# A change to a kernel

A Trainium2 kernel in raw Bass. Each change is traced through the code before it is run; then its result is given, and at the end why.

## The inputs

From the reference program:

~~~python
D_MODEL = 1024
BATCH = 1
SEQ = 512
DEPTH = 4
N_MIXERS = 3
EXPAND = 2
D_INNER = EXPAND * D_MODEL
POOL_WINDOWS = (2, 4, 8, 16)
N_POOL_GROUPS = len(POOL_WINDOWS)
POOL_GROUP = D_INNER // N_POOL_GROUPS
CONV_WIDTH = 3
N_HEADS = 16
QK_NOPE_DIM = 128
QK_ROPE_DIM = 64
V_HEAD_DIM = D_INNER // N_HEADS
Q_LORA_RANK = 384
KV_LORA_RANK = 256
MLA_IN_DIM = Q_LORA_RANK + KV_LORA_RANK + QK_ROPE_DIM + D_INNER
ATTN_SCALE = (QK_NOPE_DIM + QK_ROPE_DIM) ** -0.5
ROPE_BASE = 10000.0
Q_BLOCK = 128
NORM_EPS = 1e-6
MAX_POS_OFFSET = 1024
N_POOL = (DEPTH + 2) // 3
N_CONV = (DEPTH + 1) // 3
N_MLA = DEPTH // 3
DEPTH_2 = 2
CHUNK = 64
EPS = 1e-6
ROPE_THETA = 10000.0
SB_HEAD_DIM = 64
SB_WIDTH = D_MODEL // 2
SB_HEADS = SB_WIDTH // SB_HEAD_DIM
DF_HEAD_DIM = 64
DF_WIDTH = D_MODEL - SB_WIDTH
DF_HEADS = DF_WIDTH // (2 * DF_HEAD_DIM)
MIX_WIDTH = SB_WIDTH + DF_WIDTH
PROJ_WIDTH = 3 * SB_WIDTH + 3 * DF_WIDTH
D_FF = 4 * D_MODEL
_drawn_inputs = setup_inputs
def setup_inputs(seed=0):
    out = dict(first_inputs(seed))
    for name, value in second_inputs(seed + 1).items():
        if name != "x":
            out[name + "_2"] = value
    return out
def setup_inputs(seed=0):
    import zlib
    import numpy as np
    out = dict(_drawn_inputs(seed))
    spreads = {}
    factors = {'pool_scale': 3.173,
     'mla_norm': 8.0,
     'mla_q_norm': 8.0,
     'mla_kv_norm': 8.0,
     'attn_norm_2': 4.046,
     'subln_norm_2': 7.638,
     'lam_q2_2': 8.0,
     'mlp_norm_2': 3.677,
     'final_norm_2': 2.827}
    for name, (base, spread) in spreads.items():
        noise = np.random.default_rng([zlib.crc32(name.encode()), seed]).standard_normal(out[name].shape)
        drawn = base * np.exp(spread * noise) if base else spread * noise
        out[name] = __import__('jax').numpy.asarray(drawn.astype(out[name].dtype))
    for name, factor in factors.items():
        out[name] = (out[name] * factor).astype(out[name].dtype)
    return out
~~~

## The kernel

This version passes the check below. Parts that the changes do not touch are left out, as marked.

~~~python
import math
from contextlib import ExitStack
import numpy as np
import concourse.bass as bass
from concourse import mybir
F32 = mybir.dt.float32
F32R = mybir.dt.float32r
I32 = mybir.dt.int32
ALU = mybir.AluOpType
ACT = mybir.ActivationFunctionType
AXX = mybir.AxisListType.X
S = 512
# ... lines 13 to 25 left out
MLA_SCALE = 192.0**-0.5
# ... lines 27 to 36 left out
C_ID, C_ONE, C_TRI, C_CAUS, C_CHUNK, C_STRICT, C_INV, C_CNT, C_SGN, C_EPS = (
    0, 128, 256, 384, 512, 640, 768, 769, 769 + 64, 769 + 65)
NCONST = 769 + 66
class Queues:
# ... lines 41 to 53 left out
    def put(self, eng, method, *a, w=(), inc=True, sem=None, **kw):
        need = {}
        for s, v in self.flat(w):
            need[s] = max(need.get(s, 0), v)
        waits = []
        for s, v in need.items():
            if self.seen[eng].get(s, 0) < v:
                self.seen[eng][s] = v
                waits.append((self.sems[s], v))
        step = 16 if sem is not None else 1
        name = sem if sem is not None else eng
        if inc:
            self.count[name] += step
        self.lists[eng].append((waits, method, a, kw, (self.sems[name], step) if inc else None))
        return (name, self.count[name])
    def run(self, eng, handle):
        for waits, method, a, kw, inc in self.lists[eng]:
# ... lines 71 to 73 left out
            if inc:
                ins.then_inc(*inc)
class Slot:
    def __init__(self, ap):
        self.ap = ap
        self.ready = []
        self.free = []
def program(nc, D, out, stages=99):
    ctx = ExitStack()
    with ctx:
        def sb(name, cols, dt=F32, parts=128):
            return ctx.enter_context(nc.sbuf_tensor(name, [parts, cols], dt))
        x = [Slot(sb(f"x{i}", S)) for i in range(8)]
        XH = [Slot(sb(f"xh{i}", S, F32R)) for i in range(8)]
        XL = [Slot(sb(f"xl{i}", S, F32R)) for i in range(8)]
        YH = [Slot(sb(f"yh{i}", S, F32R)) for i in range(8)]
        YL = [Slot(sb(f"yl{i}", S, F32R)) for i in range(8)]
        G = [Slot(sb(f"g{i}", S, F32R)) for i in range(20)]
        SETS = [[Slot(sb(f"s1{i}", 1280)), Slot(sb(f"s2{i}", 1280)), Slot(sb(f"pth{i}", 1280, F32R)),
# ... lines 93 to 103 left out
        ACC = Slot(sb("acc", S))
        COS = Slot(sb("cos", S))
        SIN = Slot(sb("sin", S))
# ... lines 107 to 110 left out
        small = sb("small", 64)
        PS = [Slot(ctx.enter_context(nc.psum_tensor(f"ps{i}", [128, S], F32))) for i in range(8)]
        names = ["pe", "act", "dve", "pool", "c0", "out", "rope", "cos", "sin", "lam", "fn"] + [f"raw{i}" for i in range(NRAW)] + \
                [f"in{i}" for i in range(4)]
        q = Queues({n: ctx.enter_context(nc.semaphore(f"s_{n}")) for n in names})
        put = q.put
        V, A, P, PE = nc.vector, nc.scalar, nc.gpsimd, nc.tensor
        def f(ap):
            return ap.bitcast(F32)
        ident = const[:, C_ID:C_ID + 128]
        ones = const[:, C_ONE:C_ONE + 128]
        m_caus = const[:, C_CAUS:C_CAUS + 128]
        m_chunk = const[:, C_CHUNK:C_CHUNK + 128]
        m_strict = const[:, C_STRICT:C_STRICT + 128]
        eps = const[:, C_EPS:C_EPS + 1]
# ... lines 126 to 131 stand in the diff
            return b
        def temp():
            t = T[rings["t"] % 4]
            rings["t"] += 1
            return t
        held_back = []
        def flush():
            work = held_back[:]
            held_back.clear()
            for g in work:
                g()
        units = []
        wstate = {"emitted": 0, "used": 0}
        def emit_unit(n):
            src, ncol, dup = units[n]
            r, h, l = raw[n % NRAW], WH[n % NSPLIT], WL[n % NSPLIT]
            landed = put("sp", nc.sync.dma_start, r.ap[:, 0:ncol], src, w=r.free, sem=f"raw{n % NRAW}")
            if not dup:
                th = put("act", A.activation, h.ap[:, 0:ncol], r.ap[:, 0:ncol], ACT.Copy, w=[landed, h.free])
                tl = put("dve", V.tensor_tensor, l.ap[:, 0:ncol], r.ap[:, 0:ncol], f(h.ap[:, 0:ncol]),
                         ALU.subtract, w=[landed, th, l.free])
            else:
# ... lines 154 to 156 left out
                for d in range(2):
                    th = put("act", A.activation, hv[:, :, d, :], rv, ACT.Copy, w=[landed, h.free])
                    tl = put("dve", V.tensor_tensor, lv[:, :, d, :], rv, f(hv[:, :, d, :]),
# ... lines 160 to 162 left out
        def prefetch():
# ... lines 164 to 176 left out
        def mm3(o, lh, ll, rh, rl, start, stop, w=(), inc=False):
            mm(o, lh, rh, start, False, w=w)
            mm(o, lh, rl, False, False)
            return mm(o, ll, rh, False, stop, inc=inc)
        def gemm8(act_h, act_l, after=None):
            u = take_unit()
            b = bank()
            for k in range(8):
                c = slice(k * 128, k * 128 + 128)
                tok = mm3(b.ap[:, :], u[0].ap[:, c], u[1].ap[:, c], act_h[k].ap[:, :], act_l[k].ap[:, :],
                          k == 0, k == 7,
                          w=[act_h[k].ready, act_l[k].ready] + ([u[0].ready, u[1].ready, b.free] if k == 0 else []),
                          inc=(k == 7))
# ... lines 190 to 195 left out
        def split(h, l, src, w, cols=slice(0, S), rows=slice(0, 128)):
            th = put("act", A.activation, h.ap[rows, cols], src, ACT.Copy, w=[w, h.free])
            tl = put("dve", V.tensor_tensor, l.ap[rows, cols], src, f(h.ap[rows, cols]), ALU.subtract,
                     w=[w, th, l.free])
            h.ready, l.ready = [th], [tl]
            return th, tl
        def square_in(src, w, first):
            t = temp()
            ts = put("act", A.activation, t.ap[:, 0:S], src, ACT.Square, w=[w, t.free])
            if first:
                ta = put("pool", P.tensor_copy, ACC.ap[:, :], t.ap[:, 0:S], w=[ts, ACC.free])
            else:
                ta = put("pool", P.tensor_tensor, ACC.ap[:, :], ACC.ap[:, :], t.ap[:, 0:S], ALU.add,
                         w=[ts, ACC.ready])
            t.free = [ta]
            ACC.ready = [ta]
            return ts
        def rstd(dst, n, w=()):
# ... lines 214 to 224 stand in the diff
        def rstd_rows(col):
            b = bank()
            for i in range(4):
# ... lines 228 to 237 stand in the diff
            ts = square_in(x[m].ap[:, :], w, m == 0)
            g = vcol(gain, gi)
            th = put("act", A.activation, XH[m].ap[:, :], x[m].ap[:, :], ACT.Copy, scale=g, w=[w, XH[m].free])
            tl = put("dve", V.scalar_tensor_tensor, XL[m].ap[:, :], x[m].ap[:, :], g, f(XH[m].ap[:, :]),
                     ALU.mult, ALU.subtract, w=[w, th, XL[m].free])
            XH[m].ready, XL[m].ready = [th], [tl]
            x[m].free = [ts, th, tl]
        def add_out(m, b, done):
            t = put("dve", V.tensor_tensor, x[m].ap[:, :], b.ap[:, :], x[m].ap[:, :], ALU.add,
# ... lines 247 to 253 left out
        def job(specs, body):
            jobs.append((specs, body))
        def out_proj(wt, rb, done):
            for m in range(8):
                def body(m=m):
                    b = gemm8(YH, YL)
# ... lines 260 to 265 left out
        def mul_r(dst, cols, b, w=()):
# ... lines 267 to 271 left out
        c_ready = [put("sp", nc.sync.dma_start, const[:, :], D["const"], sem="c0"),
                   put("sp", nc.sync.dma_start, vec[:, :], D["vec"], sem="c0")]
# ... lines 274 to 277 left out
        def load_x():
            for tb in range(4):
                s = tok_in[tb % 2]
                ld = put("sp", nc.sync.dma_start, s.ap[:, 0:1024], D["x"][tb * 128:tb * 128 + 128, :],
                         w=s.free, sem=f"in{tb}")
# ... lines 283 to 419 left out
        def rotate(src, w, h, l):
# ... lines 421 to 431 left out
            def last():
                t1.free = [split(h, l, t1.ap[:, 0:S], tc)]
# ... lines 434 to 444 left out
        def softmax_exp(blocks, scale, base, tn):
            te = []
            for i, (b, n, dst, c0) in enumerate(blocks):
                te.append(put("act", A.activation, dst.ap[:, c0:c0 + n], b.ap[:, 0:n], ACT.Exp,
                              bias=small[:, base + 4 + i:base + 5 + i], scale=scale,
                              accum_out=small[:, base + 8 + i:base + 9 + i], w=[tn, dst.free]))
                b.free = [te[-1]]
            return te
# ... lines 453 to 456 left out
        OFF = [0, 128, 384, 768]
        KOFF = [0, 512, 896, 1152]
        def turn_probs(src, PTH, PTL):
            fr_h, fr_l = PTH.free, PTL.free
            for kbs in ((0,), (1,), (2, 3)):
                b = bank()
                c = 0
                for kb in kbs:
                    for qb in range(kb, 4):
                        last = kb == kbs[-1] and qb == 3
                        tok = put("pe", PE.transpose, b.ap[:, c:c + 128],
                                  src.ap[:, OFF[qb] + kb * 128:OFF[qb] + kb * 128 + 128], ident,
                                  w=[src.ready, b.free], inc=last)
                        c += 128
                k0 = KOFF[kbs[0]]
                th, tl = split(PTH, PTL, b.ap[:, 0:c], tok, cols=slice(k0, k0 + c))
                b.free = [th, tl]
            PTH.ready, PTL.ready = [th], [tl]
            src.free = [tok]
        def mla_layer(done):
            w_lat, w_z, w_kv, w_out = D["mla_lat"], D["mla_z"], D["mla_kv"], D["mla_out"]
            w_qe, w_qo = D["mla_qe"], D["mla_qo"]
            QH, QL_, KVH, KVL, KRH, KRL = G[0:3], G[3:6], G[6:8], G[8:10], G[10], G[11]
            qh, ql, kh, kl, rh, rl, vh, vl = G[12:20]
            X1, X2 = SETS[1][0:2]
            QF = [Slot(X1.ap[:, 0:S]), Slot(X1.ap[:, S:2 * S]), Slot(X2.ap[:, 0:S])]
            Z3 = [Slot(S2.ap[:, 0:S]), Slot(S2.ap[:, S:2 * S]), Slot(X2.ap[:, S:2 * S])]
# ... lines 484 to 490 stand in the diff
                ang = T[0].ap[:, 0:S]
                t = put("dve", V.tensor_copy, ang, pi_, w=[ld, T[0].free])
                t = put("dve", V.tensor_scalar, ang, ang, const[:, C_INV:C_INV + 1], None, ALU.mult, w=[t])
                for dst, turn, back in ((SIN, 0.0, 0.0), (COS, 0.25, math.pi / 2)):
                    k = T[1].ap[:, 0:S]
                    r = dst.ap[:, :]
                    t = put("dve", V.tensor_scalar, k, ang, 1.0 / TWO_PI, turn, ALU.mult, ALU.add, w=[t, T[1].free])
                    t = put("dve", V.tensor_scalar, k, k, MAGIC, None, ALU.add, w=[t])
                    t = put("dve", V.tensor_scalar, k, k, MAGIC, None, ALU.subtract, w=[t])
                    t = put("dve", V.scalar_tensor_tensor, r, k, -C1, ang, ALU.mult, ALU.add, w=[t])
                    t = put("dve", V.scalar_tensor_tensor, r, k, -C2, r, ALU.mult, ALU.add, w=[t])
                    t = put("dve", V.scalar_tensor_tensor, r, k, -C3, r, ALU.mult, ALU.add, w=[t])
                    if back:
                        t = put("dve", V.tensor_scalar, r, r, back, None, ALU.add, w=[t])
                    t = put("dve", V.tensor_scalar, r, r, PI_LO, -PI_LO, ALU.min, ALU.max, w=[t])
                    t = put("act", A.activation, r, r, ACT.Sin, w=[t])
                    if dst is SIN:
                        t = put("dve", V.tensor_scalar, r, r, const[:, C_SGN:C_SGN + 1], None, ALU.mult, w=[t])
# ... lines 509 to 515 stand in the diff
                for c in range(n):
                    a = QF[c].ap[:, 0:S]
                    t = put("dve", V.tensor_tensor, a, a, rq.ap[:, 0:S], ALU.mult, w=[QF[c].ready, rq.ready])
                    th = put("act", A.activation, H[c].ap[:, :], a, ACT.Copy, scale=vcol(nm, c),
                             w=[t, H[c].free])
                    tl = put("dve", V.scalar_tensor_tensor, L[c].ap[:, :], a, vcol(nm, c), f(H[c].ap[:, :]),
                             ALU.mult, ALU.subtract, w=[t, th, L[c].free])
                    H[c].ready, L[c].ready = [th], [tl]
                    QF[c].free = [th, tl]
                rq.free = [t]
            def lat_body(i):
# ... lines 527 to 532 left out
                t = mul_r(QF[j], slice(0, S), b)
                square_in(QF[j].ap[:, 0:S], t, j == 0)
            for i in range(5):
                job([(w_lat[:, i * 1024:(i + 1) * 1024], 1024, False)], lambda i=i: lat_body(i))
            def kr_body():
# ... lines 538 to 540 left out
                tk = mul_r(t, slice(0, S), b)
# ... lines 542 to 546 left out
            def qk_body(h):
# ... lines 548 to 550 left out
                if not e:
                    b = bank()
                    for k in range(3):
                        c = slice(k * 256 + 128, k * 256 + 256)
                        tok = mm3(b.ap[:, :], u[0].ap[:, c], u[1].ap[:, c], QH[k].ap[:, :], QL_[k].ap[:, :],
                                  k == 0, k == 2, w=[u[0].ready, u[1].ready, b.free, QH[k].ready, QL_[k].ready],
                                  inc=(k == 2))
# ... lines 558 to 605 left out
                def last():
                    tr = softmax_sums(blocks, 16, te)
                    pr.ready = [put("dve", V.tensor_scalar, pr.ap[:, c0:c0 + n], pr.ap[:, c0:c0 + n],
                                    small[:, 28 + i:29 + i], None, ALU.mult, w=[te, tr])
                                for i, (b, n, _, c0) in enumerate(blocks)]
# ... lines 611 to 618 left out
            def pv(h):
# ... lines 620 to 633 left out
                def last():
                    t.free = [split(YH[h % 8], YL[h % 8], t.ap[:, 0:S], ty)]
                    for s in SETS[1]:
                        s.free = [ty, tok]
                    S2.free = [ty]
# ... lines 639 to 643 left out
            for h in range(16):
                job([], lambda h=h: scores(h))
                if h < 15:
# ... lines 647 to 657 left out
                    job(qk_specs(h + 1), body2)
                else:
                    job([], lambda: (flush(), turn_probs(pr, PTH, PTL), pv(15), flush()))
                if h % 8 == 7:
                    job([], flush)
# ... lines 663 to 670 left out
                x[m].ready = [t]
                x[m].free = []
                if m == 0:
                    ACC.free = ACC.free + [R.ready]
                finish_x(m, t, "attn_norm0", m)
# ... lines 676 to 684 stand in the diff
                t = temp()
                ld = put("sp", nc.sync.dma_start, t.ap[:, 0:256], D["lam"][l], w=[t.free], sem="lam")
                a = t.ap[:, 0:256].rearrange("p (a b c) -> p a b c", a=2, b=2)
                tt = put("dve", V.tensor_tensor, t.ap[:, 256:384].rearrange("p (a c) -> p a c", a=2),
                         a[:, :, 0, :], a[:, :, 1, :], ALU.mult, w=[ld])
                tt = put("dve", V.tensor_reduce, small[:, 56:58],
                         t.ap[:, 256:384].rearrange("p (a c) -> p a c", a=2), AXX, ALU.add, w=[tt])
                t.free = [tt]
                tt = put("act", A.activation, small[:, 58:60], small[:, 56:58], ACT.Exp, w=[tt])
                tt = put("dve", V.scalar_tensor_tensor, LAM, small[:, 58:59], linit, small[:, 59:60],
                         ALU.add, ALU.subtract, w=[tt])
# ... lines 696 to 700 left out
            job([], scalars)
            def v_bodies(which):
                def body():
                    bs = [bank() for _ in range(4)]
                    for u4 in range(4):
                        u = take_unit()
                        for tb in range(4):
                            for kk in range(2):
                                k = 2 * u4 + kk
                                c = slice(kk * 512, kk * 512 + 512)
                                tc = slice(tb * 128, tb * 128 + 128)
                                tok = mm3(bs[tb].ap[:, :], XH[k].ap[:, tc], XL[k].ap[:, tc], u[0].ap[:, c],
                                          u[1].ap[:, c], k == 0, k == 7,
                                          w=[bs[tb].free, u[0].ready, u[1].ready, XH[k].ready, XL[k].ready],
                                          inc=(k == 7 or (tb == 3 and kk == 1)))
                            if u4 == 3:
                                bs[tb].ready = [tok]
                        give_unit(u, tok)
                        if which == 0 and u4 == 3:
                            rstd(R, 1024)
                            st["rt"] = rstd_rows(0)
                    for s in XH + XL:
                        s.free = [tok]
                    VH, VL = VS[which]
                    for tb in range(4):
                        rt = small[:, tb:tb + 1]
                        b = bs[tb]
                        th = put("act", A.activation, VH[tb].ap[:, :], b.ap[:, :], ACT.Copy, scale=rt,
                                 w=[b.ready, st["rt"], VH[tb].free])
                        tl = put("dve", V.scalar_tensor_tensor, VL[tb].ap[:, :], b.ap[:, :], rt,
                                 f(VH[tb].ap[:, :]), ALU.mult, ALU.subtract,
                                 w=[b.ready, st["rt"], th, VL[tb].free])
                        b.free = [th, tl]
# ... lines 734 to 740 stand in the diff
                    tk = mul_r(t, slice(0, S), b)
                    t.free = [rotate(t.ap[:, 0:S], tk, h, l_)]
# ... lines 743 to 749 stand in the diff
                A1, A2, PH, PL = SETS[e]
                qh, ql, kh, kl = QK[p % 2]
                rr = slice(64 * e, 64 * e + 64)
                free1, free2 = A1.free, A2.free
                PH.seg = {}
                A2.seg = {}
                work = []
                for kbs, k0, n in reversed(GR):
                    b = bank()
                    for kb in kbs:
                        o = b.ap[:, KOFF[kb] - k0:KOFF[kb] - k0 + 512 - 128 * kb]
                        kc, qc = slice(kb * 128, kb * 128 + 128), slice(kb * 128, 512)
                        tok = mm3(o, kh.ap[rr, kc], kl.ap[rr, kc], qh.ap[rr, qc], ql.ap[rr, qc], True, True,
                                  w=[b.free, kh.ready, kl.ready, qh.ready, ql.ready], inc=(kb == kbs[-1]))
                    work.append((kbs, k0, n, b, tok))
                for s in (qh, ql, kh, kl):
                    s.free = [tok]
                part = []
# ... lines 768 to 797 stand in the diff
                A1, A2, PH, PL = SETS[h % 2]
                work = []
                for kbs, k0, n in reversed(GR):
                    b = bank()
                    for kb in reversed(kbs):
                        for jb in range(kb, 4):
                            lhs = trir if jb == kb else onesr
                            c0 = KOFF[kb] - k0
                            o = b.ap[:, c0 + 128 * (jb - kb):c0 + 512 - 128 * kb]
                            c = slice(KOFF[jb], KOFF[jb] + 512 - 128 * jb)
                            mm(o, lhs[:, :], PH.ap[:, c], jb == kb, False,
                               w=[PH.seg[jb], b.free, onesr_ready, trir_ready])
                            tok = mm(o, lhs[:, :], PL.ap[:, c], False, jb == 3,
                                     inc=(jb == 3 and kb == kbs[0]))
                    work.append((kbs, k0, n, b, tok))
                PH.free, PL.free = [tok], [tok]
# ... lines 814 to 820 stand in the diff
                    t = put("act", A.activation, a, a, ACT.Exp, w=[t])
                    for kb in kbs:
# ... lines 823 to 831 stand in the diff
                    c = slice(KOFF[kb], KOFF[kb] + 512 - 128 * kb)
                    tok = mm3(b.ap[:, kb * 128:512], VH[kb].ap[:, col], VL[kb].ap[:, col], PH.ap[:, c],
                              PL.ap[:, c], kb == 0, kb == 3,
                              w=[b.free, PH.ready, PL.ready, VH[kb].ready, VL[kb].ready], inc=(kb == 3))
                for s in [PH, PL] + VH + VL:
                    s.free = [tok]
                return b, tok
            def sb_pv(h):
                p, e = h // 2, h % 2
                rr = slice(64 * e, 64 * e + 64)
                b, tok = pv(h, slice(p * 128, p * 128 + 128), SETS[e][2], SETS[e][3], *VS[0])
                b.free = [split(YH[p], YL[p], b.ap[rr, :], tok, rows=rr)]
            def df_scores(h):
                GA, GB = SETS[h % 2][0:2]
# ... lines 846 to 863 stand in the diff
                    GA.ready = []
                    for blocks, base, te in todo:
                        tr = softmax_sums(blocks, base, te)
                        rc1 = small[:, base + 13:base + 16:2]
                        tm = put("dve", V.tensor_scalar, rc1, rc1, LAM, -1.0, ALU.mult, ALU.mult,
                                 w=[tr, st["lam"]])
                        t0 = [put("dve", V.tensor_scalar, GA.ap[:, c0:c0 + n], GA.ap[:, c0:c0 + n],
                                  small[:, base + 12 + i:base + 13 + i], None, ALU.mult, w=[te, tr])
                              for i, (b, n, _, c0) in enumerate(blocks) if i % 2 == 0]
                        for i in (1, 3):
                            _, n, _, c0 = blocks[i]
                            t = put("dve", V.scalar_tensor_tensor, GA.ap[:, c0:c0 + n], GB.ap[:, c0:c0 + n],
                                    small[:, base + 12 + i:base + 13 + i], GA.ap[:, c0:c0 + n],
                                    ALU.mult, ALU.add, w=[tm, t0])
                            GA.ready = GA.ready + [t]
                    GB.free = [t]
                held_back.append(last)
            def df_turn(h):
                turn_probs(SETS[h % 2][0], SETS[h % 2][2], SETS[h % 2][3])
            def df_pv(h):
                b, tok = pv(h, slice(h * 128, h * 128 + 128), SETS[h % 2][2], SETS[h % 2][3], *VS[1])
                t = put("act", A.activation, OB.ap[:, :], b.ap[:, :], ACT.Copy, w=[tok, OB.free])
                b.free = [t]
                square_in(OB.ap[:, :], t, True)
                OB.ready = [t]
            def df_norm(h):
                rs = temp()
                rstd(rs, 128)
                ty = put("dve", V.scalar_tensor_tensor, OB.ap[:, :], OB.ap[:, :], GS, rs.ap[:, 0:S],
                         ALU.mult, ALU.mult, w=[OB.ready, ACC.free, rs.ready, st["lam"]])
# ... lines 894 to 900 stand in the diff
                return [(w_qk[0, 8 + h], 1024, False)], lambda: proj(DQK[h][0], DQK[h][1], True)
            def dfk(h):
                return [(w_qk[0, 12 + h], 1024, False)], lambda: proj(DQK[h][2], DQK[h][3], True)
            def steps(*fs):
                job([], lambda: [g() for g in fs])
            def flushed():
                job([], flush)
            def wo_half(half, u, done):
                def body():
                    un = take_unit()
                    for m in (2 * u, 2 * u + 1):
                        b = bank()
                        for k in range(4):
                            c = slice(k * 256 + (m % 2) * 128, k * 256 + (m % 2) * 128 + 128)
                            yh, yl = YH[4 * half + k], YL[4 * half + k]
                            tok = mm3(b.ap[:, :], un[0].ap[:, c], un[1].ap[:, c], yh.ap[:, :], yl.ap[:, :],
                                      k == 0, k == 3, w=[yh.ready, yl.ready, un[0].ready, un[1].ready, b.free],
                                      inc=(k == 3))
                        b.ready = [tok]
                        for k in range(4):
                            YH[4 * half + k].free = [tok]
# ... lines 922 to 961 stand in the diff
                b = gemm8(XH, XL)
                if qd == 0 and i == 0:
                    rstd(R, 1024)
                t = temp()
# ... lines 966 to 969 left out
                ty = put("pool", P.tensor_tensor, a, a, a, ALU.mult, w=[tr])
                t.free = [split(YH[i], YL[i], a, ty)]
            for qd in range(4):
                for i in range(8):
                    job([(w1[0, qd * 8 + i], 1024, False)], lambda qd=qd, i=i: ff_body(qd, i))
                out_proj(w2, qd, done if qd == 3 else None)
        out_toks = []
        def final_out():
            gt = S1
            ldg = put("sp", nc.sync.dma_start, gt.ap[:, 0:1024], D["fn2"], w=S1.free, sem="fn")
            for tb in range(4):
                o = [raw[tb].ap[:, 0:S], raw[tb].ap[:, S:2 * S]]
                accs = []
                for half in range(2):
# ... lines 984 to 989 left out
                    ta = put("act", A.activation, S2.ap[:, 0:S], b.ap[:, :], ACT.Square,
# ... lines 991 to 997 left out
                t = put("act", A.activation, small[:, c + 4:c + 5], small[:, c:c + 1], ACT.Sqrt, bias=eps,
                        scale=1.0 / 1024, w=[t])
                t = put("dve", V.reciprocal, small[:, c + 8:c + 9], small[:, c + 4:c + 5], w=[t])
                for half in range(2):
                    t2 = put("dve", V.scalar_tensor_tensor, o[half], o[half], small[:, c + 8:c + 9],
                             gt.ap[:, half * 512:half * 512 + 512], ALU.mult, ALU.mult, w=[t, ldg])
                    out_toks.append(put("sp", nc.sync.dma_start,
                                        out[0, tb * 128:tb * 128 + 128, half * 512:half * 512 + 512], o[half],
                                        w=[t2], sem="out"))
        def final_raw():
            for tb in range(4):
                for m in range(8):
                    out_toks.append(put("sp", nc.sync.dma_start, out[0, tb * 128:tb * 128 + 128, m * 128:m * 128 + 128],
                                        x[m].ap[:, tb * 128:tb * 128 + 128], w=[x[m].ready], sem="out"))
# ... lines 1012 to 1036 left out
        for specs, _ in jobs:
            units.extend(specs)
        for _, body in jobs:
# ... lines 1040 to 1162 left out
~~~

## The check

Each version is built for the chip and then run in the instruction-level simulator with its race detector on. The run must end, and the outputs must be finite and agree with the reference within bounds. A version can fail by a data race, a semaphore race, a deadlock, NaN or inf, wrong values, a read of memory that it has not written, or a refusal by the build. The simulator fills memory that was never written with NaN and refuses most reads of bytes that still belong to an earlier tile.

## Change 1, to the kernel above

~~~diff
--- before.py
+++ after.py
@@ -126,6 +126,7 @@
         def vcol(name, i):
             return vec[:, VEC[name] + i:VEC[name] + i + 1]
         rings = {"ps": 0, "t": 0}
+        tables = {"log": False}
         def bank():
             b = PS[rings["ps"] % 8]
             rings["ps"] += 1
@@ -214,11 +215,14 @@
             b = bank()
             tok = mm(b.ap[:, :], ones, ACC.ap[:, :], True, True, w=[ACC.ready, b.free, c_ready], inc=True)
             ACC.free = [tok]
+            if not tables["log"]:
+                put("act", A.preload_act_table_set, "natural_log_exp_and_others", inc=False)
             t = temp()
-            ta = put("act", A.activation, t.ap[:, 0:S], b.ap[:, :], ACT.Sqrt, bias=eps, scale=1.0 / n,
+            ta = put("act", A.activation, t.ap[:, 0:S], b.ap[:, :], ACT.Ln, bias=eps, scale=1.0 / n,
                      w=[tok, t.free])
             b.free = [ta]
-            tv = put("dve", V.reciprocal, dst.ap[:, 0:S], t.ap[:, 0:S], w=[ta, dst.free, w])
+            tv = put("act", A.activation, dst.ap[:, 0:S], t.ap[:, 0:S], ACT.Exp, scale=-0.5,
+                     w=[ta, dst.free, w])
             t.free = [tv]
             dst.ready = [tv]
             dst.free = []
@@ -228,10 +232,11 @@
                 tok = mm(b.ap[:, i:i + 1], ACC.ap[:, i * 128:i * 128 + 128], ones[:, 0:1], True, True,
                          w=[ACC.ready, b.free], inc=(i == 3))
             ACC.free = ACC.free + [tok]
-            ta = put("act", A.activation, small[:, col + 4:col + 8], b.ap[:, 0:4], ACT.Sqrt, bias=eps,
+            ta = put("act", A.activation, small[:, col + 4:col + 8], b.ap[:, 0:4], ACT.Ln, bias=eps,
                      scale=1.0 / 1024, w=[tok, small_state.free])
             b.free = [ta]
-            tv = put("dve", V.reciprocal, small[:, col:col + 4], small[:, col + 4:col + 8], w=[ta])
+            tv = put("act", A.activation, small[:, col:col + 4], small[:, col + 4:col + 8], ACT.Exp, scale=-0.5,
+                     w=[ta])
             return tv
         small_state = Slot(None)
         def finish_x(m, w, gain, gi):
@@ -484,7 +489,7 @@
             VV = ((vh, vl), (Slot(SETS[1][2].ap[:, 0:S]), Slot(SETS[1][3].ap[:, 0:S])))
             for z in Z3:
                 z.free = [S2.free, X2.free]
-            def tables():
+            def rope():
                 pi_ = T[3].ap[:, 0:S].bitcast(I32)
                 ld = put("sp", nc.sync.dma_start, pi_, D["pos"],
                          w=T[3].free, sem="rope")
@@ -509,7 +514,7 @@
                     dst.ready = [t]
                 for s in T:
                     s.free = [t]
-            job([], tables)
+            job([], rope)
             def latent_norm(n, H, L, nm):
                 rq = temp()
                 rstd(rq, 128 * n)
@@ -676,9 +681,9 @@
         def second_layer(l, done, first):
             w_qk, w_v, w_o, w1, w2 = D[f"qk{l}"], D[f"v{l}"], D[f"wo{l}"], D[f"ff1{l}"], D[f"ff2{l}"]
             linit = 0.8 - 0.6 * math.exp(-0.3 * l)
-            VS = ((G[0:4], G[4:8]), (G[8:12], G[12:16]))
+            VS = ((G[0:4], G[4:8]), (G[12:16], G[0:4]))
             QK = (G[8:12], G[12:16])
-            DQK = (G[16:20], [YH[6], YL[6], YH[7], YL[7]], G[0:4], G[16:20])
+            DQK = ([YH[4], YL[4], YH[5], YL[5]], [YH[6], YL[6], YH[7], YL[7]], G[16:20], G[8:12])
             LAM, GS = small[:, 60:61], small[:, 61:62]
             st = {}
             def scalars():
@@ -734,7 +739,7 @@
                         VH[tb].ready, VL[tb].ready = [th], [tl]
                         small_state.free = [th, tl]
                 return [(w_v[which, u4], 1024, False) for u4 in range(4)], body
-            def proj(h, l_, rot):
+            def proj(h, l_, rot, scale=1.0):
                 b = gemm8(XH, XL)
                 t = temp()
                 if rot:
@@ -743,7 +748,11 @@
                 else:
                     tk = mul_r(t, slice(0, S), b)
                     flush()
-                    t.free = [split(h, l_, t.ap[:, 0:S], tk)]
+                    th = put("act", A.activation, h.ap[:, :], t.ap[:, 0:S], ACT.Copy, scale=scale,
+                             w=[tk, h.free])
+                    tl = put("dve", V.scalar_tensor_tensor, l_.ap[:, :], t.ap[:, 0:S], scale, f(h.ap[:, :]),
+                             ALU.mult, ALU.subtract, w=[tk, th, l_.free])
+                    h.ready, l_.ready, t.free = [th], [tl], [th, tl]
             GR = (((0,), 0, 512), ((1,), 512, 384), ((2, 3), 896, 384))
             def sb_scores(h):
                 p, e = h // 2, h % 2
@@ -768,30 +777,32 @@
                 for kbs, k0, n, b, tok in work:
                     c = slice(k0, k0 + n)
                     src, L_, B_ = b.ap[:, 0:n], A1.ap[:, c], A2.ap[:, c]
-                    ta = put("act", A.activation, L_, src, ACT.Abs, scale=0.125, w=[tok, free1])
-                    t2 = put("dve", V.tensor_scalar, B_, src, 0.0, 0.125, ALU.min, ALU.mult, w=[ta, free2])
-                    part.append([kbs, k0, n, b, ta, t2, c, src, L_, B_])
+                    ta = put("act", A.activation, L_, src, ACT.Abs, w=[tok, free1])
+                    part.append([kbs, b, ta, c, src, L_, B_])
                 for g in part:
-                    g[4] = put("act", A.activation, g[8], g[8], ACT.Exp, scale=-1.0, w=[g[4]])
+                    g[2] = put("act", A.activation, g[5], g[5], ACT.Exp, scale=-1.0, w=[g[2]])
                 for g in part:
-                    g[4] = put("act", A.activation, g[8], g[8], ACT.Ln, bias=1.0, w=[g[4]])
+                    g[2] = put("act", A.activation, g[5], g[5], ACT.Ln, bias=1.0, w=[g[2]])
+                return A1, A2, PH, PL, free2, part
+            def sb_keep(A1, A2, PH, PL, free2, part):
+                for g in part:
+                    kbs, b, t, c, src, L_, B_ = g
+                    tb = put("dve", V.scalar_tensor_tensor, B_, src, 0.0, L_, ALU.min, ALU.subtract,
+                             w=[t, free2])
+                    t = put("dve", V.scalar_tensor_tensor, L_, src, 0.0, L_, ALU.max, ALU.add, w=[tb])
+                    b.free = [t]
+                    for kb in kbs:
+                        A2.seg[kb] = [tb]
+                        dg = A1.ap[:, KOFF[kb]:KOFF[kb] + 128]
+                        t = put("pool", P.tensor_tensor, dg, dg, m_strict, ALU.mult, w=[t])
+                    g[2] = t
                 def last():
                     free_p = (PH.free, PL.free)
-                    for g in part:
-                        kbs, k0, n, b, t, t2, c, src, L_, B_ = g
-                        g[5] = t2 = put("dve", V.tensor_tensor, B_, B_, L_, ALU.subtract, w=[t, t2])
-                        t = put("dve", V.scalar_tensor_tensor, L_, src, -0.125, B_, ALU.mult, ALU.add, w=[t2])
-                        b.free = [t]
-                        for kb in kbs:
-                            dg = A1.ap[:, KOFF[kb]:KOFF[kb] + 128]
-                            t = put("pool", P.tensor_tensor, dg, dg, m_strict, ALU.mult, w=[t])
-                        g[4] = t
-                    for kbs, k0, n, b, t, t2, c, src, L_, B_ in part:
+                    for kbs, b, t, c, src, L_, B_ in part:
                         PH.free, PL.free = free_p
                         th, tl = split(PH, PL, L_, t, cols=c)
                         for kb in kbs:
                             PH.seg[kb] = [th, tl]
-                            A2.seg[kb] = [t2]
                     A1.ready = [th, tl]
                 held_back.append(last)
             def sb_between(h):
@@ -814,7 +825,7 @@
                 part = []
                 for kbs, k0, n, b, tok in work:
                     a = A1.ap[:, k0:k0 + n]
-                    t = put("dve", V.tensor_tensor, a, b.ap[:, 0:n], A2.ap[:, k0:k0 + n], ALU.add,
+                    t = put("dve", V.tensor_tensor, a, A2.ap[:, k0:k0 + n], b.ap[:, 0:n], ALU.subtract,
                             w=[tok, A2.seg[kbs[0]], A1.ready])
                     b.free = [t]
                     A2.free = [t]
@@ -823,9 +834,13 @@
                         dg = A1.ap[:, KOFF[kb]:KOFF[kb] + 128]
                         t = put("pool", P.tensor_tensor, dg, dg, m_strict, ALU.mult, w=[t])
                     part.append((k0, n, a, t))
-                for k0, n, a, t in part:
-                    th, tl = split(PH, PL, a, t, cols=slice(k0, k0 + n))
-                A1.free = [th, tl]
+                def last():
+                    free_p = (PH.free, PL.free)
+                    for k0, n, a, t in part:
+                        PH.free, PL.free = free_p
+                        th, tl = split(PH, PL, a, t, cols=slice(k0, k0 + n))
+                    A1.free = [th, tl]
+                return last
             def pv(h, col, PH, PL, VH, VL):
                 b = bank()
                 for kb in range(4):
@@ -846,18 +861,28 @@
                 qh, ql, kh, kl = DQK[h]
                 todo = []
                 for i, qbs in enumerate(((0, 1), (2, 3))):
-                    blocks = []
+                    blocks, banks = [], []
                     for qb in qbs:
                         qc, n = slice(qb * 128, qb * 128 + 128), 128 * (qb + 1)
                         for m in range(2):
                             rr = slice(64 * m, 64 * m + 64)
-                            b = bank()
-                            tok = mm3(b.ap[:, 0:n], qh.ap[rr, qc], ql.ap[rr, qc], kh.ap[rr, 0:n], kl.ap[rr, 0:n],
+                            if m == 0 or qb > 1:
+                                b = bank()
+                                banks.append(b)
+                            c0 = n * m if qb < 2 else 0
+                            view = Slot(b.ap[:, c0:c0 + n])
+                            tok = mm3(view.ap, qh.ap[rr, qc], ql.ap[rr, qc], kh.ap[rr, 0:n], kl.ap[rr, 0:n],
                                       True, True, w=[qh.ready, ql.ready, kh.ready, kl.ready, b.free], inc=True)
-                            b.ready = [tok]
-                            blocks.append((b, n, (GA, GB)[m], OFF[qb]))
+                            view.ready = [tok]
+                            blocks.append((view, n, (GA, GB)[m], OFF[qb]))
+                    tok_all = [b.ready for b, _, _, _ in blocks]
+                    for b, _, _, _ in blocks:
+                        b.ready = tok_all
                     tn = softmax_max(blocks, m_chunk, 0.125, 16 + 16 * i)
-                    todo.append((blocks, 16 + 16 * i, softmax_exp(blocks, 0.125, 16 + 16 * i, tn)))
+                    te = softmax_exp(blocks, 0.125, 16 + 16 * i, tn)
+                    todo.append((blocks, 16 + 16 * i, te))
+                    for b in banks:
+                        b.free = te
                 for s in (qh, ql, kh, kl):
                     s.free = [tok]
                 def last():
@@ -894,7 +919,7 @@
                 rs.free = [ty]
                 OB.free = [split(YH[4 + h], YL[4 + h], OB.ap[:, :], ty)]
             def sbq(p):
-                return [(w_qk[0, p], 1024, False)], lambda: proj(QK[p % 2][0], QK[p % 2][1], False)
+                return [(w_qk[0, p], 1024, False)], lambda: proj(QK[p % 2][0], QK[p % 2][1], False, 0.125)
             def sbk(p):
                 return [(w_qk[0, 4 + p], 1024, False)], lambda: proj(QK[p % 2][2], QK[p % 2][3], False)
             def dfq(h):
@@ -922,40 +947,53 @@
                             YL[4 * half + k].free = [tok]
                         if m % 2:
                             give_unit(un, tok)
+                            flush()
                         add_out(m, b, done)
                 return [(w_o[half, u], 1024, False)], body
             job(*v_bodies(0))
-            job([], lambda: put("act", A.preload_act_table_set, "natural_log_exp_and_others", inc=False))
+            def table(on):
+                if on:
+                    put("act", A.preload_act_table_set, "natural_log_exp_and_others", inc=False)
+                tables["log"] = on
+            job([], lambda: table(True))
             job(*sbq(0))
             job(*sbk(0))
-            filler = [[sbq(1), dfq(0)], [sbk(1)], [sbq(2), dfk(0)], [sbk(2)], [sbq(3), dfq(1)], [sbk(3)], [dfk(1)], [],
-                      [v_bodies(1)]]
+            filler = [[sbq(1), dfq(0)], [sbk(1), dfk(0)], [sbq(2)], [sbk(2), dfq(1)], [sbq(3)], [sbk(3), dfk(1)],
+                      [dfq(2)], [dfk(2), dfq(3)], [dfk(3)]]
+            def sb_step(h):
+                made = sb_scores(h) if h < 8 else None
+                last = sb_between(h - 1) if h else None
+                if made:
+                    sb_keep(*made)
+                if last:
+                    held_back.append(last)
+                if h > 1:
+                    sb_pv(h - 2)
             for h in range(9):
                 job([], prefetch)
-                if h:
-                    steps(lambda h=h: sb_between(h - 1))
-                if h < 8:
-                    steps(lambda h=h: sb_scores(h))
+                steps(lambda h=h: sb_step(h))
+                for g in filler[h]:
+                    job(*g)
+                flushed()
+            filler = [[v_bodies(1)]] + [[wo_half(0, u, None)] for u in range(4)]
+            def df_step(h):
+                if h < 4:
+                    df_scores(h)
+                if h == 0:
+                    sb_pv(7)
+                else:
+                    df_turn(h - 1)
+                if h > 1:
+                    df_norm(h - 2)
+            for h in range(5):
+                job([], prefetch)
+                steps(lambda h=h: df_step(h))
                 for g in filler[h]:
                     job(*g)
                 flushed()
                 if h:
-                    steps(lambda h=h: sb_pv(h - 1))
-            filler = [[dfq(2), dfk(2)], [dfq(3), dfk(3)], [wo_half(0, 0, None), wo_half(0, 1, None)],
-                      [wo_half(0, 2, None)]]
-            for h in range(4):
-                job([], prefetch)
-                steps(lambda h=h: df_scores(h))
-                if h:
                     steps(lambda h=h: df_pv(h - 1))
-                for g in filler[h]:
-                    job(*g)
-                flushed()
-                steps(lambda h=h: df_turn(h))
-                if h:
-                    steps(lambda h=h: df_norm(h - 1))
-            job(*wo_half(0, 3, None))
-            steps(lambda: df_pv(3), lambda: df_norm(3))
+            steps(lambda: df_norm(3), lambda: table(False))
             for u in range(4):
                 job(*wo_half(1, u, norm_done(f"mlp_norm{l}")))
             def ff_body(qd, i):
~~~

### Trace

1. The diff, hunk by hunk.
 - `tables = {"log": False}`: a Python flag.
 - `rstd`: Sqrt plus DVE reciprocal becomes ACT Ln plus ACT Exp with scale -0.5, with a preload when the flag is off. `rstd_rows`: the same in `small`, without the preload.
 - `mla_layer`: local `tables` is renamed `rope`.
 - `VS`, `DQK`: slots of G and YH/YL are reassigned.
 - `proj`: gains `scale`, with its split written out.
 - `sb_scores` is cut in two by `sb_keep`, and signs change in L_.
 - `sb_between`: subtracts, and returns its split as `last`.
 - `df_scores`: qb 0 and 1 put m = 0 and m = 1 in one PSUM bank through `view` slots.
 - `sbq` scales by 0.125.
 - `wo_half` flushes; the two head loops are rescheduled.

2. Norm arithmetic. exp(-0.5 ln(v)) = v^-0.5, the old 1/sqrt. `tv` waits `[ta, dst.free, w]`, so both the temp and the destination are guarded. In `rstd_rows`, Exp writes small[:, 0:4]. Its old readers are in `small_state.free`, waited by the Ln just ahead on ACT, and Exp waits `ta`. The Trainium skill ("ScalarE: Activation LUTs") lists both exp and ln in `natural_log_exp_and_others`. Closed.

3. Names. Does the rename leave `mla_layer` shadowing the flag? `def rope()` and `job([], rope)` replace both printed uses, and `rstd` reads the outer dict. `table(True)` runs as a job after `v_bodies(0)`, whose `rstd(R, 1024)` preloads for itself. `table(False)` runs after `df_norm(3)`. Closed.

4. Sign algebra. Q is scaled by 0.125, so src is s. L = ln(1+exp(-|s|)). B = min(s,0) - L is log sigmoid(s); L_ = max(s,0) + L is -log sigmoid(-s). `sb_between` forms A2 minus the matmul sum, which equals the old plus sum of negatives. In `sb_keep` the second DVE op overwrites L_ and waits `tb`, the reader of the old L_. Both read src only after Ln, which follows Abs on the bank. Closed.

5. `sb_step` by hand.
 - h=0: `sb_scores(0)` takes 3 banks; `sb_keep` sets their `b.free`; the filler's flush splits L_ into PH of set 0.
 - h=2: scores(2) on set 0 waits `free1`, set by between(0)'s `last`, which was flushed in step 1. `sb_between(1)` reads `PH.seg` of set 1, filled by the flush in step 1. `sb_pv(0)` then reads PH of set 0, holding probabilities flushed in step 1. Only at the later flush does keep(2)'s `last` write PH of set 0, and `free_p` is taken inside `last`, after `sb_pv(0)` set it to its `tok`.
 - h=8: `made` is None, between(7) runs, `sb_pv(6)` runs, and the flush writes set 1. `sb_pv(7)` comes in `df_step(0)`.
 `PH.seg = {}` in scores(h) touches only set h%2, while between(h-1) uses the other. Closed.

6. Bank ring in that step: 3 (scores) + 3 (between) + 1 (pv) = 7 of 8. The scores' `b.free` is set in `sb_keep` after only three further calls, so the ring does not reach them first. Closed.

7. Slots of G. QK[0] = G[8:12], last read by scores(5) (p=2). `dfq(3)` fills G[8:10] in filler[7] and `dfk(3)` G[10:12] in filler[8]. `sbq(2)` at step 2 overwrites pair 0, whose last reader was scores(1); `sbq(3)` at step 4 follows scores(3). V1 goes to G[12:16], last read by scores(7), and G[0:4], last read by `sb_pv(7)`. That is emitted in `df_step(0)` ahead of `v_bodies(1)`, and `s.free = [tok]` is waited as `VH[tb].free` and `VL[tb].free`. All loads that need XH precede `v_bodies(1)`. Closed.

8. Slots of YH. `sb_pv` writes YH[0..3]. DQK[0] (YH4, YL4, YH5, YL5) is read by df_scores(0); df_norm(0) writes YH4 in step 2 and df_norm(1) YH5 in step 3. DQK[1] is read in step 1; df_norm(2) writes YH6 in step 4. Each split waits the `s.free` that df_scores set. Closed.

9. The df loop. `df_turn(h-1)` needs GA.ready, set by `last` flushed in step h-1 (by `wo_half` or `flushed()`). `df_pv(0)` ends step 1; `df_norm(0)` consumes ACC and OB in step 2 before `df_pv(1)` rewrites them. `wo_half(0, u, None)` passes no `done`. `df_norm(3)` follows df_pv(3). The early flush in `wo_half` comes after that bank's `b.ready = [tok]`. Five fillers serve five steps. Closed.

10. Shared banks in `df_scores`. For qb=0 the views are columns 0:128 and 128:256; for qb=1, 0:256 and 256:512, exactly one bank. Banks used: 2 + 4 = 6. m=1 starts with `first_mm`, which clears bits but not data, and m=0's group is already closed, so its sums stay. `tok_all` makes every block wait for all four PE tokens, so DVE does not read a bank PE is still filling. `b.free = te` covers both Exp reads. Nested lists already occur (`z.free = [S2.free, X2.free]`), so `flat` takes them.

11. Does PE collide with itself? m=0 uses partitions 0:64 and m=1 64:128, different row tiles, and m=1 waits only `b.free` and operand readiness, not m=0's token. The Trainium skill ("PSUM — Partial Sum Buffer") says writes from different row tiles into one bank × quadrant can raise a collision on the chip. Before, each m had its own bank. This is a real exposure on hardware. Both are on one in-order PE queue and write disjoint columns, and the skill has matmuls start and complete in program order, so no byte is written twice. Whether the race detector applies the row-tile rule is not settled by any printed line; `mm` itself is left out.

12. Helper views: `softmax_exp` slices `b.ap[:, 0:n]` on a view AP, as QF's slots already do. The body of `softmax_max` is left out; the view exposes exactly n columns. The legality of immediate `scale` in `scalar_tensor_tensor` is matched by `-C1` in the kernel.

13. Weighing. Every slot reuse, sign and flush closes on a printed wait. The one open place is the two row tiles in one bank for qb 0 and 1: if judged, it would be met as a PSUM bank conflict (B) at df_scores(0). As PE order and disjoint columns leave no ordinary memory race, a pass is somewhat likelier. The riskiest access otherwise is keep(h)'s deferred write of PH, closed by `free_p = (PH.free, PL.free)` inside `last`.

Verdict before the run: it passes the check (chance of passing: 61 in 100).

### Result

The version failed with a data race.

~~~text
PsumBankConflict: PSUM bank conflict (core 0): PE WRITE(ps2) and the earlier PE WRITE(ps2) both use PSUM bank 2, partitions 0-31, and nothing orders them: the earlier instruction is PE instruction #7819 and engine PE is only synchronized with PE instructions through #7736. PSUM collision: two Tensor Engine matmuls from different row tiles (stationary operands at SBUF partitions 0 and 64, tiling mode 64x128) write the same PSUM bank quadrant (partitions 0-127 and 0-127) without ordering. The PE array runs different row tiles of one tiling mode concurrently; on trn2 this is NRT error 1004 (PSUM_COLLISION) at 4 or more fp32 columns per matmul and silently wrong sums at 1-2 columns.
Prior Instruction I-19923 :  PE Matmult out=[dt.float32@ps2_set:[[512, 128], [1, 128]]] in=[dt.float32r@yh5_set:[[512, 64], [1, 128]], dt.float32r@yl4_set:[[512, 64], [1, 128]]] start_tensor_calc=False stop_tensor_calc=True tile_size=(64, 128) tile_position=(0, 0)  update:S[s_pe]++1
Current Instruction I-19924 :  PE Matmult out=[dt.float32@ps2_set+128:[[512, 128], [1, 128]]] in=[dt.float32r@yh5_set+32768:[[512, 64], [1, 128]], dt.float32r@yh4_set+32768:[[512, 64], [1, 128]]] start_tensor_calc=True stop_tensor_calc=False tile_size=(64, 128) tile_position=(64, 0) 
~~~

## Trying a fix

Step 11 found it: in `df_scores(0)`, I-19923 ends m=0 (`yl4`, row tile 0) and I-19924 starts m=1 (`yh4`, row tile 64), both in `ps2`, PE synchronized only through #7736. Sharing each bank between qb 0 and 1 of one m keeps one row tile per bank.

~~~diff
--- before.py
+++ after.py
@@ -867,8 +867,10 @@
                         for m in range(2):
                             rr = slice(64 * m, 64 * m + 64)
-                            if m == 0 or qb > 1:
+                            if qb != 1:
                                 b = bank()
                                 banks.append(b)
-                            c0 = n * m if qb < 2 else 0
+                            else:
+                                b = banks[m]
+                            c0 = OFF[qb] if qb < 2 else 0
                             view = Slot(b.ap[:, c0:c0 + n])
                             tok = mm3(view.ap, qh.ap[rr, qc], ql.ap[rr, qc], kh.ap[rr, 0:n], kl.ap[rr, 0:n],
~~~

Each m now has its own bank for qb 0 and 1: columns 0:128 and 128:384, within 512. The count stays 2 + 4 banks, and block order, `tok_all` and `b.free = te` are unchanged. `sb_scores` already puts two closed groups of one row tile in a bank. The left-out `softmax_max` and a later fault hidden by this stop remain the risks; a pass is likelier. Chance of passing: 82 in 100.

The patched version passed the check.

The pass confirms that one row tile per bank for `qb` 0 and 1 satisfies the check, and no later fault appeared; the patched version was not run on a chip. The patch cures the fault without an added wait. It still uses two banks for these four products, so it gives up only the pairing of both m in a bank. A wait by m = 1 on m = 0's token would also order the pair in the shared bank, but that was not tried.

## Why change 1 failed

Two matmuls from different row tiles of one tiling mode may not write one PSUM bank quadrant without ordering. The message states the rule, and so does the PSUM page that step 11 cites. Queue order and disjoint columns do not satisfy it. Before the change a separate `bank()` for each `qb` and m kept the two row tiles apart. A chip is harmed too: that page measures the collision error at 4 or more columns, and these write 128.

The trace in hindsight. Step 11 found the exact pair, then weighed this against it: "Both are on one in-order PE queue and write disjoint columns". It rightly called the pair a real exposure on hardware, but let program order and disjoint columns count as if they might excuse it. The Trainium skill ("TensorE: Matmul & The Clock Gate") has matmuls on different row groups start about 4 ns apart and overlap. Completion in order does not prevent two writes in one cycle, and the collision concerns a bank quadrant, not bytes.

`rr`, `c0 = n * m` and the wait list, which lacks the first product's token, were all printed and sufficed. The body of `mm` is left out, but `mm3` passes it no other wait for the second product, and the message shows that the two are not ordered.

Step 13 then made the pass likelier on the same false ground. Step 10's "m=0's group is already closed" leans on that order too, since nothing makes m = 1 wait until m = 0 has finished. The patched version removes that question, because both groups in a bank then use one row tile.

To carry over. When a change packs several matmuls into one PSUM bank, compare the start partitions of their contraction operands. Different row tiles of one tiling mode that write the same quadrant of a bank need a semaphore wait or an explicit drain that orders them, or separate banks or quadrants, even on one PE queue and with disjoint columns.
